# A change to a kernel

A Trainium2 kernel in raw Bass. Each change is traced through the code before it is run; then its result is given, and at the end why.

## The inputs

From the reference program:

~~~python
D_MODEL = 1024
BATCH = 1
SEQ = 256
DEPTH = 2
DEC_BATCH = 1
DEC_SEQ = 256
PAST_LEN = 128
CHUNK = 128
A_GROUPS = 8
A_WIDTH = D_MODEL
A_GROUP_DIM = A_WIDTH // A_GROUPS
B_HEADS = 8
B_HEAD_DIM = D_MODEL // (2 * B_HEADS)
B_WIDTH = B_HEADS * 2 * B_HEAD_DIM
Q_BLOCK = 128
ATTN_SCALE = B_HEAD_DIM ** -0.5
N_BUCKETS = 32
MAX_DIST = 128
D_FF = 2816
CONV_W = 3
EPS = 1e-6
SPLITS = (A_WIDTH, 2 * A_WIDTH, 2 * A_WIDTH + B_WIDTH, 2 * A_WIDTH + 2 * B_WIDTH,
          2 * A_WIDTH + 3 * B_WIDTH, 2 * A_WIDTH + 3 * B_WIDTH + D_MODEL)
IN_COLS = 2 * A_WIDTH + 3 * B_WIDTH + 2 * D_MODEL
kernel_name = "hybrid_sgu_diffattn_encoder"
_drawn_inputs = setup_inputs
def setup_inputs(seed: int = 0) -> dict:
    key = jax.random.key(seed)
    ks = jax.random.split(key, 20)
    f32 = jnp.float32
    nrm = lambda k, shape, scale: jax.random.normal(k, shape, f32) * scale
    return {
        "x_prompt": nrm(ks[0], (BATCH, SEQ, D_MODEL), 1.0),
        "x_sample": nrm(ks[1], (DEC_BATCH, DEC_SEQ, D_MODEL), 1.0),
        "rel_bias": nrm(ks[2], (N_BUCKETS, B_HEADS), 0.5),
        "g_mix": 1.0 + nrm(ks[3], (DEPTH, D_MODEL), 0.02),
        "w_in": nrm(ks[4], (DEPTH, D_MODEL, IN_COLS), D_MODEL ** -0.5),
        "sgu_g": 1.0 + nrm(ks[5], (DEPTH, A_WIDTH), 0.02),
        "sgu_w": nrm(ks[6], (DEPTH, A_GROUPS, CHUNK, CHUNK), 0.5 * CHUNK ** -0.5),
        "sgu_b": 1.0 + nrm(ks[7], (DEPTH, A_GROUPS, CHUNK), 0.1),
        "lam_qk": nrm(ks[8], (DEPTH, 4, B_HEAD_DIM), 0.1),
        "sub_g": 1.0 + nrm(ks[9], (DEPTH, 2 * B_HEAD_DIM), 0.02),
        "w_br": nrm(ks[10], (DEPTH, 2, A_WIDTH, D_MODEL), A_WIDTH ** -0.5),
        "w_out": nrm(ks[11], (DEPTH, D_MODEL, D_MODEL), D_MODEL ** -0.5),
        "g_ffn": 1.0 + nrm(ks[12], (DEPTH, D_MODEL), 0.02),
        "w_up": nrm(ks[13], (DEPTH, D_MODEL, 2 * D_FF), D_MODEL ** -0.5),
        "conv_w": nrm(ks[14], (DEPTH, CONV_W, 2 * D_FF), CONV_W ** -0.5),
        "conv_b": nrm(ks[15], (DEPTH, 2 * D_FF), 0.02),
        "w_down": nrm(ks[16], (DEPTH, D_FF, D_MODEL), D_FF ** -0.5),
        "g_final": 1.0 + nrm(ks[17], (D_MODEL,), 0.02),
    }
def setup_inputs(seed=0):
    import zlib
    import numpy as np
    out = dict(_drawn_inputs(seed))
    spreads = {}
    factors = {'sgu_g': 8.0, 'sub_g': 5.281, 'g_ffn': 3.088, 'conv_b': 2.908, 'g_final': 2.869}
    for name, (base, spread) in spreads.items():
        noise = np.random.default_rng([zlib.crc32(name.encode()), seed]).standard_normal(out[name].shape)
        drawn = base * np.exp(spread * noise) if base else spread * noise
        out[name] = __import__('jax').numpy.asarray(drawn.astype(out[name].dtype))
    for name, factor in factors.items():
        out[name] = (out[name] * factor).astype(out[name].dtype)
    return out
~~~

## The kernel

This version passes the check below. Parts that the changes do not touch are left out, as marked.

~~~python
import math
import numpy as np
import concourse.bass as bass
from concourse import mybir
F32 = mybir.dt.float32
F32R = mybir.dt.float32r
ALU = mybir.AluOpType
ACT = mybir.ActivationFunctionType
AX = mybir.AxisListType
LN_EXP = "natural_log_exp_and_others"
P = 128
D_MODEL = 1024
KT = D_MODEL // P
SEQ = 256
REQS = 2
N = REQS * SEQ
# ... lines 17 to 20 left out
D_FF = 2816
FT = D_FF // P
# ... lines 23 to 27 left out
CW = 256
PAIRS = D_MODEL // CW
FSLOT = D_FF // CW
# ... lines 31 to 37 left out
S_O = S_M2 + 2 * PAIRS
S_F = S_O + PAIRS
S_D = S_F + 2 * FSLOT
SLOTS = S_D + 3 * PAIRS
NS = 8
S_S = S_F + NS
SZ = S_D - S_S
PLAIN = SLOTS - SZ
HALVES = 2 * PLAIN
UNITS = 4 * HEADS
assert SLOTS % 2 == 0 and NS % 2 == 0
def nth(s):
    assert s < S_S or s >= S_D
    return s if s < S_S else s - SZ
# ... lines 52 to 67 left out
def bucket_onehot():
    f = np.float32
    half = N_BUCKETS // 2
    exact = half // 2
    rel = np.arange(-(SEQ - 1), SEQ)
# ... lines 73 to 77 left out
def encoder_kernel(nc, x_prompt, x_sample, rel_bias, g_mix, w_in, sgu_g, sgu_w, sgu_b, lam_qk, sub_g,
# ... lines 79 to 82 left out
    bias_rows = nc.dram_tensor("bias_rows", [HEADS, 2 * SEQ], F32, kind="Internal")
# ... lines 84 to 125 left out
    x_res = sb("x_res", 135, [P, KT, N])
    u_t = sb("u_t", 151, [P, KT, N])
    bias_t = sb("bias_t", 167, [P, HEADS, 3 * P])
    logit = [sb(f"logit{i}", 179 + 2 * i, [P, 2, SEQ]) for i in range(2)]
    attn = [sb(f"attn{i}", 183 + i, [P, SEQ]) for i in range(2)]
    attn_t = [sb(f"attn_t{i}", 185 + 2 * i, [P, 2, SEQ]) for i in range(2)]
# ... lines 132 to 155 left out
    conv = [sb(f"conv{i}", 195 + 2 * i, [P, REQS, SEQ]) for i in range(2)]
    act = [sb(f"act{i}", 131 + 2 * i, [P, REQS, SEQ]) for i in range(2)]
    g_f32 = sb("g_f32", 151, [P, FT, N])
    h = [sb(f"h{j}", kb, [P, 4, N]) for j, kb in enumerate((159, 183))]
    h_t = sb("h_t", 167, [P, 4, 4, SEQ])
    h_low = sb("h_low", 135, [P, KT, N], F32R)
    h_set = sb("h_set", 87, [P, 11, 4, SEQ], F32R)
    s234 = [sb(f"s234_{i}", kb, [P, 12, P]) for i, kb in enumerate((66, 60, 167))]
    m5 = [sb(f"m5_{i}", 72 + i, [P, SEQ]) for i in range(2)]
# ... lines 165 to 176 left out
    buckets = sb("buckets", 157, [N_BUCKETS, 2 * SEQ - 1])
# ... lines 178 to 180 left out
    bias_v = sb("bias_v", 187, [HEADS, 2 * SEQ])
# ... lines 182 to 206 left out
    log_ok, rms_ok = sem("log_ok"), sem("rms_ok")
# ... lines 208 to 226 left out
    conv1_ok, conv0_ok, conv2_ok = sem("conv1_ok"), sem("conv0_ok"), sem("conv2_ok")
    rms_p_ok, h_ok, h_t_ok = sem("rms_p_ok"), sem("h_ok"), sem("h_t_ok")
    h_hi_ok, h_lo_vector, h_lo_pool = sem("h_hi_ok"), sem("h_lo_vector"), sem("h_lo_pool")
    staged, s_add, s_hi, s_lo, s1_low = sem("staged"), sem("s_add"), sem("s_hi"), sem("s_lo"), sem("s1_low")
    block_done, seeded, block_sum = sem("block_done"), sem("seeded"), sem("block_sum")
    spilled2, reloaded2 = sem("spilled2"), sem("reloaded2")
    act_ok, gated_ok, g_hi_ok, g_lo_ok = sem("act_ok"), sem("gated_ok"), sem("g_hi_ok"), sem("g_lo_ok")
    x_in = [[sem(f"x_in{part}{r}") for r in range(REQS)] for part in range(3)]
# ... lines 235 to 250 left out
    X_PARTS = (slice(0, 2 * P), slice(2 * P, 4 * P), slice(4 * P, 8 * P))
# ... lines 252 to 259 left out
    def turn_of(l, p, o):
        return (o + 2) % 4 if (l, p) == (0, 0) else o
    def par_cols(l, b, n):
        return bank[TRANS][:, 2 * P * l + P * b:2 * P * l + P * b + n]
    def evac_n(l, e):
        return l * EVACS + (e + 1)
    def slot_evac(s, half):
        return 2 * nth(s) + half
    def down_evac(pair, half):
        return 2 * nth(S_D) + 2 * pair + half
    def proj_n(l, s, half, off=0):
        return l * HALVES + off + (2 * nth(s) + half + 1)
    def low_n(l, s, off=0):
        return l * PLAIN + off + nth(s) + 3
    def h_block(j, n):
        return h[j][:, :, SEQ * n:SEQ * (n + 1)]
    def tap(j, ab, t):
        c = C_CONV + (2 * j + ab) * FT + t
        return par[:, c:c + 1]
    def conv_n(l, z, half):
        return l * 2 * (2 * FSLOT) + 2 * (NS + z) + half + 1
# ... lines 281 to 286 stand in the diff
    H_VECTOR, H_POOL = (0, 1, 2, 3), (4, 5, 6)
    H_AT = (0, 1, 3, 5, 6, 8, 9)
    def h_source(q):
        return {0: lambda: h_block(0, 0), 3: lambda: h_block(1, 0), 5: lambda: h_block(1, 1)}[q]() if q in (0, 3, 5) \
            else h_t[:, {1: 0, 2: 1, 4: 2, 6: 3}[q], :, :]
    def h_hi(q):
        return h_set[:, H_AT[q], :, :]
    def h_lo(q):
        if q in (0, 3, 5):
            return h_low[:, 4 * (q > 0):4 * (q > 0) + 4, SEQ * (q == 5):SEQ * (q == 5) + SEQ]
        return h_set[:, H_AT[q] + 1, :, :]
    def half_out(z, half):
        b = 3 * (z % 2)
        return banks[:, b:b + 2, 0:SEQ] if half == 0 else banks[:, b + 2, :].rearrange("p (r n) -> p r n", r=REQS)
    def region(z, r):
        at = 3 * (z % 2)
        b, c = {"c11": (at, 0), "c12": (at + 1, 0), "c21": (at + 2, 0), "c22": (at + 2, 1), "m5": (6, 0)}[r]
        return banks[:, b, SEQ * c:SEQ * (c + 1)]
    def s_temp(z):
        return 2 if z == 0 else z % 2
# ... lines 307 to 328 left out
    def _(sp):
# ... lines 330 to 342 left out
        for r in range(REQS):
            sp.wait_ge(x_in[1][r], 16)
        load_x(2)
        for l in range(DEPTH):
            def load(s, src, off=0, n=8):
                if S_S <= s - 2 < S_D:
                    sp.wait_ge(s_add, 4 * (l * SZ + s - 2 - S_S) + 4)
                    sp.wait_ge(s_lo, 4 * (l * SZ + s - 2 - S_S) + 4)
# ... lines 351 to 365 left out
            for p in range(PAIRS):
                for n in range(4):
# ... lines 368 to 381 left out
                    if (p, n) == (0, 2):
# ... lines 383 to 385 left out
                        sp.dma_start(x_spill.ap(), x_res[:, :, :]).then_inc(spilled, 16)
                        sp.dma_start(sgu_raw[:, :, :], mixing_w).then_inc(sguw_in, 16)
                    if (p, n) == (1, 0):
                        sp.wait_ge(sguw_t, l * 2 + 2)
                        sp.wait_ge(bias_out, 16)
                        toeplitz = bass.AP(bias_rows, 0, [[1, P], [2 * SEQ, HEADS], [1, 3 * P]])
# ... lines 392 to 401 left out
              .then_inc(sgu_in, 16)
            sp.dma_start(sbias_b[:, :, :].rearrange("p g t -> p (g t)"), sbias_row)\
              .then_inc(sgu_in, 16)
            for j in range(1, PAIRS):
                load(S_M1, block_of(w_in, j * CW + COL_GB), off=2 * j)
                load(S_M1 + 1, block_of(br, j * CW, (KT, KT)), off=2 * j)
            for j in range(0, PAIRS):
                load(S_M2, block_of(w_in, j * CW + COL_GA), off=2 * j)
                load(S_M2 + 1, block_of(br, j * CW), off=2 * j)
            sp.wait_ge(ya_lo_ok, l * 8 + 8)
            sp.dma_start(x_res[:, :, :], x_spill.ap()).then_inc(reloaded, 16)
            for j in range(0, PAIRS // 2):
                for n in range(2):
                    load(S_O + n, block_of(w_out, (2 * j + n) * CW), off=2 * j)
            for i in range(0, FSLOT):
                load(S_F + 2 * i, block_of(w_up, i * CW))
                load(S_F + 2 * i + 1, block_of(w_up, i * CW + D_FF))
                if i == 0:
                    sp.wait_ge(evacuated, evac_n(l, slot_evac(S_F - 1, 1)))
                    sp.wait_ge(reloaded2, 16 * l)
# ... lines 422 to 427 stand in the diff
                    for n in range(2):
                        for c, kt in enumerate(DCH):
                            s = S_D + 6 * j + 3 * n + c
                            load(s, block_of(w_down, (2 * j + n) * CW, kt), n=kt[1])
                            if s == S_D + 1:
                                reload()
            else:
                for g in range(2):
                    for c, (k0, n) in enumerate(OCH):
                        s = S_D + 6 * g + c
                        if s < S_D + 2:
                            sp.wait_ge(s_add, 4 * (l * SZ + s - 2 - S_S) + 4)
                            sp.wait_ge(s_lo, 4 * (l * SZ + s - 2 - S_S) + 4)
                        else:
                            sp.wait_ge(lo_vector, low_n(l, s - 2))
                            sp.wait_ge(lo_pool, low_n(l, s - 2))
                        sp.dma_start(raw[s % 2][:, 0:2 * n, :].rearrange("p (k two) c -> p k (two c)", two=2),
                                     w_down[l].rearrange("(t p) c -> p t c", p=P)[:, k0:k0 + n, g * 2 * CW:(g + 1) * 2 * CW])\
                          .then_inc(raw_in[s % 2], 16)
                        if s == S_D + 1:
# ... lines 448 to 451 left out
        sp.wait_ge(spilled2, 16 * DEPTH)
# ... lines 453 to 459 left out
    def _(pool):
# ... lines 461 to 475 left out
        for part, done in ((slice(0, 4), first_lo), (slice(4, 8), lo_pool)):
# ... lines 477 to 479 left out
        for l in range(DEPTH):
            def split(s, off=0, n=8):
                p_ = s % 2
                pool.wait_ge(hi_split, 2 * (l * PLAIN + off) + 2 * (nth(s) + 1))
                for k in range(kd(s), n):
                    last = nc.gpsimd.tensor_tensor(w_lo[p_][:, k, :], raw[p_][:, k, :], f32(w_hi[p_][:, k, :]), ALU.subtract)
                last.then_inc(lo_pool, 1)
# ... lines 487 to 511 left out
            def operand_lo(q):
                pool.wait_ge(h_hi_ok, l * 7 + H_ACT.index(q) + 1)
                if q == 5:
                    pool.wait_ge(spilled2, 16 * l + 16)
                    pool.wait_ge(h_t_ok, l * 4 + 4)
                nc.gpsimd.tensor_tensor(h_lo(q), h_source(q), f32(h_hi(q)), ALU.subtract).then_inc(h_lo_pool, 1)
            def block_lo(z, n):
                Z, p = l * SZ + z, z % 2
# ... lines 520 to 526 left out
            for s in range(S_F + 2, S_S):
# ... lines 528 to 532 left out
            for z in range(1, SZ):
# ... lines 534 to 550 left out
    def _(sc):
        def norm_operands(norm, m, ready, scale):
            sc.wait_ge(evacuated, ready)
            nc.scalar.activation(xg_hi[:, m, :], x_res[:, m, :], ACT.Identity, scale=scale).then_inc(xg_hi_ok, 1)
# ... lines 555 to 558 left out
            nc.scalar.activation(sq[m % 2][:, :], x_res[:, m, :], ACT.Square).then_inc(sq_ok, 1)
        def split_slot(l, s, off=0, n=8, free=True):
            sc.wait_ge(raw_in[s % 2], (l * SLOTS + off) * 8 + 16 * (s // 2 + 1))
            if S_S <= s - 2 < S_D:
                sc.wait_ge(block_done, 7 * (l * SZ + s - 2 - S_S) + 7)
            elif free:
# ... lines 565 to 570 left out
        def norm_rms(norm):
# ... lines 572 to 575 left out
            nc.scalar.activation(rms[:, :], ln_buf[:, :], ACT.Exp, scale=-0.5).then_inc(rms_ok, 1)
        def first_hi(m):
            sc.wait_ge(setup_t, m + 1)
            nc.scalar.activation(xg_hi[:, m, :], x_bank(m)[:, :], ACT.Identity, scale=gain_in0[:, m:m + 1]).then_inc(xg_hi_ok, 1)
# ... lines 580 to 594 left out
        for m in KEPT_ACT:
            sc.wait_ge(xg_lo_ok, m + 1)
            nc.scalar.activation(x_res[:, m, :], x_bank(m)[:, :], ACT.Copy).then_inc(x_kept_act, 1)
        sc.wait_ge(bias_v_ok, 1)
        nc.scalar.dma_start(bias_rows.ap()[:, 0:2 * SEQ - 1], bias_v[:, 0:2 * SEQ - 1]).then_inc(bias_out, 16)
# ... lines 600 to 611 left out
        for l in range(DEPTH):
            if l:
                nc.scalar.preload_act_table_set(LN_EXP)
            def split(s, off=0, n=8, free=True):
                split_slot(l, s, off, n, free)
            def qk_hi(p, o):
# ... lines 618 to 624 left out
                for m in range(2):
                    rows = slice(64 * m, 64 * m + 64)
                    last = nc.scalar.activation(dst[rows, m, :], t[rows, :], ACT.Copy)
                last.then_inc(qk_hi_ok, 1)
                if o >= 2:
                    for m in range(2):
                        rows, other = slice(64 * m, 64 * m + 64), slice(64 - 64 * m, 128 - 64 * m)
                        last = nc.scalar.activation(dst[other, m, :], t[rows, :], ACT.Copy)
                    last.then_inc(k_dup_ok, 1)
            def k_copy(p, half):
                h = 2 * p + half
                sc.wait_ge(qk_lo_vector, l * 16 + 4 * p + (turn_of(l, p, 2 + half) + 1))
                for m in range(2):
                    rows, other = slice(64 * m, 64 * m + 64), slice(64 - 64 * m, 128 - 64 * m)
# ... lines 639 to 687 left out
            def attention_window(r, i):
# ... lines 689 to 698 left out
                elif r + 1 < PAIRS:
# ... lines 700 to 793 left out
                                         merged[half][:, :], ACT.Copy).then_inc(m_hi_ok, 1)
            for n in range(PAIRS):
                split(S_O + n + 1)
                for half in range(2):
                    m = 2 * n + half
                    norm_operands(2 * l + 1, m, evac_n(l, slot_evac(S_O + n, half)), par[:, C_FFN + m:C_FFN + m + 1])
            def operand_hi(q):
                if q in (0, 3, 5):
                    sc.wait_ge(h_ok, l * KT + (4 if q == 0 else 8))
                else:
                    sc.wait_ge(h_t_ok, l * 4 + {1: 1, 2: 2, 4: 3, 6: 4}[q])
                nc.scalar.activation(h_hi(q), h_source(q), ACT.Copy).then_inc(h_hi_ok, 1)
            def conv_centre(n, half):
                ab, i = n % 2, n // 2
                sc.wait_ge(evacuated, evac_n(l, slot_evac(S_F + n, half)))
                if ab == 0 and i:
                    sc.wait_ge(gated_ok, (l * FSLOT + i - 1) * 2 + half + 1)
                if ab:
                    sc.wait_ge(act_ok, (l * FSLOT + i) * 2 + half + 1)
                nc.scalar.activation(conv[half][:, :, :], up_bank(n, half).rearrange("p (r n) -> p r n", r=REQS), ACT.Identity,
# ... lines 814 to 824 stand in the diff
            def block_hi(z, n):
                Z, p = l * SZ + z, z % 2
                t = s_temp(z)
                out, src = ((a1_hi[p][:, :, :], raw[p][:, :, 0:P]), (s1_hi[p][:, :, :], stage_bank()),
                            (s234_hi[t][:, :, :], s234[t][:, :, :]), (a22_hi[p][:, :, :], raw[p][:, 4:8, P:2 * P]))[n]
                if n == 0:
                    sc.wait_ge(raw_in[p], l * SLOTS * 8 + 16 * ((S_S + z) // 2 + 1))
                    if z < 2:
                        sc.wait_ge(proj_done, proj_n(l, S_S + z - 2, 1))
                    else:
# ... lines 835 to 840 stand in the diff
                if z >= 2 and n == 1:
                    sc.wait_ge(block_sum, 2 * (Z - 2) + 2)
                if n == 0 and z == 0:
                    sc.wait_ge(conv2_ok, conv_n(l, -2, 1))
                if n == 2 and z == 0:
                    sc.wait_ge(conv2_ok, conv_n(l, -1, 0))
                sc.wait_ge(block_done, 7 * Z + n + 1)
                out = (region(z, "c12"), m5[z % 2][:, :], region(z, "c21"))[n]
                nc.scalar.activation(out, region(z, ("c11", "m5", "c12")[n]), ACT.Copy).then_inc(seeded, 1)
            def block_centre(z, half):
                Z, ab, i = l * SZ + z, z % 2, (NS + z) // 2
                if half == 0:
# ... lines 853 to 894 stand in the diff
                if z:
                    for half in range(2):
                        block_centre(z - 1, half)
                seed(z, 0)
                if z < SZ - 1:
                    block_hi(z + 1, 0)
                    seed(z, 1)
                    block_hi(z + 1, 1)
                    block_hi(z + 1, 2)
                else:
                    seed(z, 1)
                    split(S_D, n=DCH[0][1] if l < DEPTH - 1 else 2 * OCH[0][1])
                    gated_hi(0)
                seed(z, 2)
                if z < SZ - 1:
                    block_hi(z + 1, 3)
                else:
                    for t in (1, 2):
                        gated_hi(t)
                if z % 2:
                    for half in range(2):
                        gelu(i, half)
                if z < SZ - 2:
                    stage(z + 2)
            for t in range(3, 5):
                gated_hi(t)
            for half in range(2):
                block_centre(SZ - 1, half)
# ... lines 923 to 925 left out
            for t in range(8, FSLOT):
# ... lines 927 to 966 left out
    def _(ve):
# ... lines 968 to 974 left out
        def low_sum(norm):
            ve.wait_ge(sum_hi_ok, norm)
            nc.vector.tensor_tensor(sum_lo[:, :], sq_sum[:, :], f32(sum_hi[:, :]), ALU.subtract).then_inc(sum_lo_ok, 1)
        def split_x(norm, m, ready, gain):
            ve.wait_ge(evacuated, ready)
            ve.wait_ge(xg_hi_ok, norm * KT + (m + 1))
            nc.vector.scalar_tensor_tensor(xg_lo[:, m, :], x_res[:, m, :], gain, f32(xg_hi[:, m, :]),
                                           ALU.mult, ALU.subtract).then_inc(xg_lo_ok, 1)
# ... lines 983 to 987 left out
        def first_lo_part(m):
            ve.wait_ge(xg_hi_ok, m + 1)
            nc.vector.scalar_tensor_tensor(xg_lo[:, m, :], x_bank(m)[:, :], gain_in0[:, m:m + 1],
                                           f32(xg_hi[:, m, :]), ALU.mult, ALU.subtract).then_inc(xg_lo_ok, 1)
        def keep_x(m):
            nc.vector.tensor_copy(x_res[:, m, :], x_bank(m)[:, :]).then_inc(x_kept, 1)
        first_weights(slice(0, 2), first_raw_in[0], first_hi_ok)
        first_weights(slice(2, 4), first_raw_in[1], hi_split)
        ve.wait_ge(table_t, 1)
        nc.vector.tensor_copy(bias_v[:, 0:2 * SEQ - 1], bank[3][0:HEADS, 0:2 * SEQ - 1]).then_inc(bias_v_ok, 1)
        for m in range(2):
            first_lo_part(m)
        first_weights(slice(4, 8), raw_in[0], hi_split)
# ... lines 1001 to 1012 left out
        for t in range(TOK):
            diag = nc.vector.tensor_scalar(sq_sum[:, t * P:(t + 1) * P], ident[:, :], x_ssq[:, t:t + 1], None, ALU.mult)
        diag.then_inc(sum_ok, KT - 1)
        def first_parameters():
# ... lines 1017 to 1021 left out
            for layer in range(DEPTH):
                nc.vector.tensor_tensor(lam_pr[:, layer], pairs[:, layer, :, 0, :], pairs[:, layer, :, 1, :], ALU.mult)\
# ... lines 1024 to 1026 left out
        def first_lambda():
# ... lines 1028 to 1036 left out
            for layer in range(DEPTH):
                nc.vector.tensor_scalar(par_all[:, layer, C_SUBS:C_SUBS + 1], par_all[:, layer, C_SUB:C_SUB + 1],
                                        1.0 - lam_init(layer), None, ALU.mult).then_inc(lam_ok, 1)
            ve.wait_ge(lam_ok, 3 * DEPTH)
        for l in range(DEPTH):
# ... lines 1042 to 1046 left out
            def split(s, off=0):
                p_ = s % 2
                ve.wait_ge(hi_split, 2 * (l * PLAIN + off) + (2 * nth(s) + 1))
                nc.vector.tensor_tensor(w_lo[p_][:, 0:kd(s), :], raw[p_][:, 0:kd(s), :], f32(w_hi[p_][:, 0:kd(s), :]),
                                        ALU.subtract).then_inc(lo_vector, 1)
            def qk_lo(p, o):
# ... lines 1053 to 1055 left out
                for m in range(2):
                    rows, other = slice(64 * m, 64 * m + 64), slice(64 - 64 * m, 128 - 64 * m)
# ... lines 1058 to 1060 left out
            def evac_round(p, place_n, half):
# ... lines 1062 to 1065 left out
                if n < 2:
                    if p == 0 and turn_of(l, p, 2 * n + half) == 0:
                        ve.wait_ge(rms_ok, 2 * l + 1)
# ... lines 1069 to 1073 left out
                    elif n == 0 and p:
                        ve.wait_ge(k_dup_ok, l * HEADS + 2 * p + (half - 1))
                    nc.vector.tensor_tensor(qk_f32[half][:, :], b[:, :], rms[:, :], ALU.mult).then_inc(evacuated, 1)
                if n == 3:
# ... lines 1078 to 1083 left out
                    for t in (2 * half, 2 * half + 1):
                        dst = va[:, p - 1:p + 1, t, :] if p % 2 else v_tok[p // 2][:, :, t, :]
                        nc.vector.tensor_scalar(dst, bank[t][:, :].rearrange("p (two c) -> p two c", two=2), rms_col[:, t:t + 1], None, ALU.mult)\
                          .then_inc(evacuated, 1)
            def softmax_in(r, i):
# ... lines 1089 to 1094 left out
                rel = bias_t[:, head:head + 1, last:last - SEQ if last >= SEQ else None:-1].to_broadcast([P, 2, SEQ])
                nc.vector.scalar_tensor_tensor(
                    logit[i % 2][:, :, :], bank[LOGIT + i % 2][:, :].rearrange("p (m k) -> p m k", m=2),
                    ATTN_SCALE, rel, ALU.mult, ALU.add).then_inc(biased, 1)
# ... lines 1099 to 1101 left out
            def softmax_out(r, i):
# ... lines 1103 to 1107 left out
                nc.vector.scalar_tensor_tensor(map_ratio[i % 2][:, :], inv[:, 1:2], par[:, C_LAM:C_LAM + 1],
                                               exp_sum[i % 2][:, 0:1], ALU.mult, ALU.mult).then_inc(ratio_ok, 1)
# ... lines 1110 to 1112 left out
                nc.vector.scalar_tensor_tensor(attn[i % 2][:, :], logit[i % 2][:, 1, :], map_ratio[i % 2][:, :],
                                               logit[i % 2][:, 0, :], ALU.mult, ALU.add).then_inc(attn_ok, 1)
            def head_scale(h):
                ve.wait_ge(head_rms_ok, l * HEADS + h + 1)
                inv = map_inv[:, h % 2, :, 0:1]
                nc.vector.tensor_tensor(inv, inv, head_rms[:, :].unsqueeze(2), ALU.mult).then_inc(head_wt_ok, 1)
# ... lines 1119 to 1121 left out
                nc.vector.tensor_tensor(head_o[:, :].rearrange("p (t d) -> p t d", t=4),
                                        bank[HEAD][:, :].rearrange("p (t d) -> p t d", t=4),
                                        inv.to_broadcast([P, 4, P]), ALU.mult).then_inc(head_o_ok, 1)
# ... lines 1125 to 1134 left out
            def head_lo(h):
                ve.wait_ge(yb_hi_ok, l * HEADS + h + 1)
                turned_head = head_f[:, h, :] if h < HEADS - 1 else bank[TRANS][:, :]
                nc.vector.scalar_tensor_tensor(yb_lo[:, h, :], turned_head, par[:, C_SUBS:C_SUBS + 1],
                                               f32(yb_hi[:, h, :]), ALU.mult, ALU.subtract).then_inc(yb_lo_ok, 1)
            for i in range(8):
# ... lines 1141 to 1146 left out
                if l and i == 0:
                    low_sum(2 * l)
# ... lines 1149 to 1159 left out
            for r in range(PAIRS):
                if r == 0:
                    softmax_in(0, 0)
                for i in range(8):
# ... lines 1164 to 1176 left out
                    elif r + 1 < PAIRS:
# ... lines 1178 to 1193 left out
                    else:
                        s, half = S_U + i // 2, i % 2
                        ve.wait_ge(proj_done, proj_n(l, s, half))
                        nc.vector.tensor_tensor(u_t[:, i, :], bank[2 * (s % 2) + half][:, :], rms[:, :], ALU.mult)\
# ... lines 1198 to 1204 left out
            def spatial_gating(j, last_head=False):
# ... lines 1206 to 1209 left out
                for t in range(TOK):
                    nc.vector.scalar_tensor_tensor(
                        va_n[:, t, :], va[:, bass.ds(j, 1), t, :].rearrange("p a c -> p (a c)"), va_rms[:, t:t + 1],
                        gain_b[:, bass.ds(j * CW, CW)], ALU.mult, ALU.mult).then_inc(va_n_ok, 1)
                split(S_M1 + 1, off=2 * j)
                for half in range(2):
                    ve.wait_ge(evacuated, evac_n(l, slot_evac(S_M1 - 1, half)) + 4 * j)
                    ve.wait_ge(proj_done, proj_n(l, S_M1, half, 4 * j))
                    nc.vector.tensor_tensor(gate[half][:, :], bank[half][:, :], rms[:, :], ALU.mult)\
# ... lines 1219 to 1231 left out
                for half in range(2):
                    ve.wait_ge(mix_b_ok, l * 8 + 2 * j + (half + 1))
                    nc.vector.tensor_tensor(mix[half][:, :], mix[half][:, :], tile(u_t, half), ALU.mult)\
# ... lines 1235 to 1239 left out
                for half in range(2):
                    ve.wait_ge(proj_done, proj_n(l, S_M1 + 1, half, 4 * j))
                    ve.wait_ge(gate_ok, l * 16 + 2 * j + (half + 1))
                    nc.vector.tensor_tensor(tile(half_m, half), bank[2 + half][:, :], gate[half][:, :], ALU.mult)\
# ... lines 1244 to 1247 left out
            with ve.Fori(0, PAIRS) as j:
# ... lines 1249 to 1251 left out
                for half in range(2):
                    ve.wait_ge(evacuated, evac_n(l, slot_evac(S_M2 - 1, half)) + 4 * j)
                    ve.wait_ge(proj_done, proj_n(l, S_M2, half, 4 * j))
                    nc.vector.tensor_tensor(gate[half][:, :], bank[half][:, :], rms[:, :], ALU.mult)\
                      .then_inc(evacuated, 1)
                split(S_M2 + 2, off=2 * j)
                for half in range(2):
                    ve.wait_ge(proj_done, proj_n(l, S_M2 + 1, half, 4 * j))
                    ve.wait_ge(gate_ok, l * 16 + 8 + 2 * j + (half + 1))
                    nc.vector.tensor_tensor(merged[half][:, :], bank[2 + half][:, :], gate[half][:, :], ALU.mult)\
                      .then_inc(evacuated, 1)
                    ve.wait_ge(evacuated, evac_n(l, slot_evac(S_M2 + 1, half)) + 4 * j)
                    nc.vector.tensor_tensor(merged[half][:, :], merged[half][:, :], tile(half_m, half), ALU.add)\
                      .then_inc(merged_ok, 1)
                for half in range(2):
                    ve.wait_ge(m_hi_ok, l * 8 + 2 * j + (half + 1))
                    nc.vector.tensor_tensor(tile(m_lo, half), merged[half][:, :], f32(tile(m_hi, half)), ALU.subtract)\
                      .then_inc(m_lo_ok, 1)
            ve.wait_ge(reloaded, l * 16 + 16)
            for n in range(PAIRS):
                split(S_O + n + 1)
                for half in range(2):
                    m, s = 2 * n + half, S_O + n
                    ve.wait_ge(proj_done, proj_n(l, s, half))
                    nc.vector.tensor_tensor(x_res[:, m, :], bank[2 * (s % 2) + half][:, :], x_res[:, m, :], ALU.add)\
                      .then_inc(evacuated, 1)
                    split_x(2 * l + 1, m, evac_n(l, slot_evac(s, half)), par[:, C_FFN + m:C_FFN + m + 1])
            def conv_count(ab, i, half):
                return (l * FSLOT + i) * 4 + 2 * ab + half + 1
            def evacuate(n, half):
                ve.wait_ge(proj_done, proj_n(l, S_F + n, half))
                nc.vector.tensor_tensor(up_bank(n, half), up_bank(n, half), rms[:, :], ALU.mult).then_inc(evacuated, 1)
            def normalise(m):
# ... lines 1285 to 1303 stand in the diff
                    ve.wait_ge(h_ok, l * KT + 8)
                    nc.vector.tensor_tensor(out, h_block(0, 1), h_block(0, 0), ALU.subtract).then_inc(h_t_ok, 1)
                if n == 1:
                    ve.wait_ge(h_t_ok, 4 * l + 1)
                    nc.vector.tensor_tensor(out, h_block(1, 1), h_t[:, 0, :, :], ALU.subtract).then_inc(h_t_ok, 1)
                if n == 2:
                    nc.vector.tensor_tensor(out, h_block(1, 1), h_block(0, 1), ALU.subtract).then_inc(h_t_ok, 1)
                if n == 3:
                    ve.wait_ge(h_t_ok, 4 * l + 2)
                    nc.vector.tensor_tensor(out, h_block(1, 0), h_t[:, 1, :, :], ALU.subtract).then_inc(h_t_ok, 1)
            def operand_lo(q):
                ve.wait_ge(h_hi_ok, l * 7 + H_ACT.index(q) + 1)
                if q in (0, 3):
                    ve.wait_ge(spilled2, 16 * l + 16)
                nc.vector.tensor_tensor(h_lo(q), h_source(q), f32(h_hi(q)), ALU.subtract).then_inc(h_lo_vector, 1)
            def block_adds(z):
                Z, r, t = l * SZ + z, raw[z % 2], s_temp(z)
                a11, a12, a22 = r[:, 0:4, 0:P], r[:, 4:8, 0:P], r[:, 4:8, P:2 * P]
                s2, s3, s4 = s234[t][:, 0:4, :], s234[t][:, 4:8, :], s234[t][:, 8:12, :]
# ... lines 1323 to 1329 stand in the diff
                    ve.wait_ge(s_hi, 4 * (Z - 2) + 3)
                    ve.wait_ge(s_lo, 4 * (Z - 2) + 3)
                nc.vector.tensor_tensor(s3, a11, stage_bank(), ALU.subtract).then_inc(s_add, 1)
                nc.vector.tensor_tensor(stage_bank(), stage_bank(), a22, ALU.add).then_inc(s_add, 1)
                ve.wait_ge(s_add, 4 * Z + 2)
                nc.vector.tensor_tensor(s2, stage_bank(), a11, ALU.subtract).then_inc(s_add, 1)
                ve.wait_ge(s_add, 4 * Z + 3)
                nc.vector.tensor_tensor(s4, a12, s2, ALU.subtract).then_inc(s_add, 1)
            def block_low(z):
                Z, p = l * SZ + z, z % 2
                ve.wait_ge(s_hi, 4 * Z + 2)
                nc.vector.tensor_tensor(s1_lo[p][:, :, :], stage_bank(), f32(s1_hi[p][:, :, :]), ALU.subtract).then_inc(s1_low, 1)
            def block_sums(z):
                Z = l * SZ + z
                ve.wait_ge(seeded, 3 * Z + 3)
                ve.wait_ge(block_done, 7 * Z + 5)
                nc.vector.tensor_tensor(region(z, "c22"), region(z, "c21"), m5[z % 2][:, :], ALU.add).then_inc(block_sum, 1)
                ve.wait_ge(block_done, 7 * Z + 6)
                nc.vector.tensor_tensor(region(z, "c12"), region(z, "c12"), m5[z % 2][:, :], ALU.add).then_inc(block_sum, 1)
            def gated_lo(t):
# ... lines 1350 to 1400 stand in the diff
            if l == DEPTH - 1:
                def out_sum(g, t):
                    cols = slice(2 * CW * g, 2 * CW * (g + 1))
                    if g == 0:
                        ve.wait_ge(proj_done, proj_n(l, S_D + 5, t // 2))
                    else:
                        ve.wait_ge(out_done, t + 1)
                    nc.vector.tensor_tensor(y_tok[:, t, cols], bank[OUT_BANK[g][t]][:, :], x_tk[:, t, cols], ALU.add)                      .then_inc(y_add_ok, 1)
                def turn_residual(a):
                    if a == 0:
                        ve.wait_ge(block_done, 7 * DEPTH * SZ)
                        ve.wait_ge(reloaded2, 16 * DEPTH)
                    for c in range(4):
                        src = x_res[32 * a:32 * a + 32, :, :].rearrange("f m (t c q) -> f m t c q", t=TOK, c=4)[:, :, :, c, :]
                        dst = x_tk[32 * c:32 * c + 32, :, :].rearrange("q t (m a f) -> q m t a f", m=KT, a=4)[:, :, :, a, :]
                        last = nc.vector.transpose(dst, src)
                    last.then_inc(x_tk_ok, 1)
                for n in range(2, 12):
                    split(S_D + n)
                    if n <= 5:
# ... lines 1421 to 1425 left out
                    if n == 9:
                        ve.wait_ge(gain_in, 16)
                        ve.wait_ge(y_sq_ok, TOK)
                        for t in range(TOK):
                            nc.vector.tensor_tensor(y_tok[:, t, 0:2 * CW], y_tok[:, t, 0:2 * CW],
                                                    gain_fin[:, 0:2 * CW], ALU.mult).then_inc(y_gain_ok, 1)
                break
            for j in range(PAIRS):
# ... lines 1434 to 1439 left out
                for half in range(2):
                    m = 2 * j + half
                    ve.wait_ge(proj_done, proj_n(l, S_D + 3 * j + 2, half))
                    nc.vector.tensor_tensor(x_res[:, m, :], bank[2 * (j % 2) + half][:, :], x_res[:, m, :], ALU.add)\
                      .then_inc(evacuated, 1)
                    split_x(2 * l + 2, m, evac_n(l, down_evac(j, half)), par[:, C_NEXT + m:C_NEXT + m + 1])
        def out_last(t):
            ve.wait_ge(y_rms_ok, t + 1)
            nc.vector.scalar_tensor_tensor(y_tok[:, t, 2 * CW:4 * CW], y_tok[:, t, 2 * CW:4 * CW], y_rms[:, t:t + 1],
                                           gain_fin[:, 2 * CW:4 * CW], ALU.mult, ALU.mult).then_inc(y_ok[0], 1)
# ... lines 1450 to 1457 left out
    def _(pe):
# ... lines 1459 to 1473 left out
        def turn_part(part, tiles, between=None):
            for r in range(REQS):
# ... lines 1476 to 1478 left out
                for m in tiles:
                    for t in (2 * r, 2 * r + 1):
                        last = turn_x(t, m)
                    if r == REQS - 1:
# ... lines 1483 to 1486 left out
        nc.tensor.matmul(bank[3][0:HEADS, 0:2 * SEQ - 1], table[:, :], buckets[:, :], start=True, stop=True).then_inc(table_t, 1)
        first_wide = [w[:, :, :].rearrange("p (k two) c -> p k (two c)", two=2) for w in (w_hi[0], w_hi[1], w_lo[0], w_lo[1])]
        def first_values():
# ... lines 1490 to 1510 left out
            for r in range(REQS):
# ... lines 1512 to 1544 left out
        for l in range(DEPTH):
# ... lines 1546 to 1549 left out
            def product(out, s, half, x_hi, x_lo, kt, k0=0, first=True, last=True, before_k=None, k_pool=None):
                cols, w = slice(half * P, (half + 1) * P), s % 2
# ... lines 1552 to 1574 left out
            def token_half(s, half):
# ... lines 1576 to 1581 left out
                for t in (2 * half, 2 * half + 1):
                    cols = slice(t * P, (t + 1) * P)
# ... lines 1584 to 1600 left out
            def logits(r, i):
# ... lines 1602 to 1611 left out
                q0 = req * SEQ + qt * P
                for m in range(2):
                    for k_part in (k_hi, k_lo):
                        mm = nc.tensor.matmul(bank[LOGIT + i % 2][:, m * SEQ:(m + 1) * SEQ], q_st[h][:, m, q0:q0 + P],
                                              k_part[h][:, m, req * SEQ:(req + 1) * SEQ],
# ... lines 1617 to 1627 left out
            def values(a):
# ... lines 1629 to 1635 left out
                elif a:
# ... lines 1637 to 1649 left out
            for n in range(4):
                for half in range(2):
                    if (l, n, half) == (0, 0, 0):
                        first_values()
                    elif (l, n) == (0, 1):
                        second_values(half)
                    elif kind(l, 0, n) < 2:
                        feature_half(S_R + n, half, xg_hi, xg_lo,
                                     before_k=x_ready(2 * l) if n + half == 0 else None)
                    elif l:
# ... lines 1660 to 1668 left out
                    if l and (n, half) == (1, 0):
                        pe.wait_ge(rms_ok, 2 * l + 1)
# ... lines 1671 to 1683 left out
            for r in range(PAIRS):
                for i in range(8):
# ... lines 1686 to 1698 left out
                    elif r + 1 < PAIRS:
# ... lines 1700 to 1718 left out
            for heads in (range(HEADS - 1), range(HEADS - 1, HEADS)):
                for half in range(2):
# ... lines 1721 to 1730 left out
                    cols = slice(half * P, (half + 1) * P)
# ... lines 1732 to 1758 left out
            feature_half(S_F, 0, xg_hi, xg_lo, before_k=x_ready(2 * l + 1))
            feature_half(S_F, 1, xg_hi, xg_lo)
            sum_partitions(2 * l + 1)
            for half in range(2):
                feature_half(S_F + 1, half, xg_hi, xg_lo)
            for n in range(2, NS):
                for half in range(2):
                    if n > 2:
                        pe.wait_ge(conv2_ok, conv_n(l, n - 3 - NS, half))
                    feature_half(S_F + n, half, xg_hi, xg_lo, out=up_bank(n, half))
            def blocks(z):
                Z, p, t = l * SZ + z, z % 2, s_temp(z)
# ... lines 1771 to 1780 left out
                def operand(q):
                    if z == 0 and q in H_VECTOR:
                        pe.wait_ge(h_lo_vector, 4 * l + H_VECTOR.index(q) + 1)
                    elif z == 0:
                        pe.wait_ge(h_lo_pool, 3 * l + H_POOL.index(q) + 1)
                if z < 2:
                    pe.wait_ge(conv2_ok, conv_n(l, z - 2, z))
                else:
                    pe.wait_ge(conv2_ok, conv_n(l, z - 2, 1))
# ... lines 1790 to 1811 left out
            for z in range(SZ):
# ... lines 1813 to 1815 left out
            with pe.Fori(0, PAIRS // 2) as jj:
                for jn in range(2):
                    for c, (k0, n) in enumerate(DCH):
                        s = S_D + 3 * jn + c
                        split_ready(s, 6 * jj)
                        for half in range(2):
                            if c == 0:
                                pe.wait_ge(conv2_ok, conv_n(l, SZ - 2 + jn, 1))
# ... lines 1824 to 1829 left out
        for g in range(2):
            for c, (k0, n) in enumerate(OCH):
# ... lines 1832 to 1836 left out
                for t in range(TOK):
                    cols, out = slice(t * P, (t + 1) * P), bank[OUT_BANK[g][t]]
                    if (g, c, t) in ((0, 0, 0), (1, 0, 0)):
                        pe.wait_ge(conv2_ok, conv_n(l, SZ - 2 + g, 1))
# ... lines 1841 to 1851 left out
                    elif t % 2:
# ... lines 1853 to 1856 left out
_OUTS = [((1, SEQ, D_MODEL), "float32"), ((1, SEQ, D_MODEL), "float32")]
# ... lines 1858 to 1871 left out
~~~

## The check

Each version is built for the chip and then run in the instruction-level simulator with its race detector on. The run must end, and the outputs must be finite and agree with the reference within bounds. A version can fail by a data race, a semaphore race, a deadlock, NaN or inf, wrong values, a read of memory that it has not written, or a refusal by the build. The simulator fills memory that was never written with NaN and refuses most reads of bytes that still belong to an earlier tile.

## Change 1, to the kernel above

~~~diff
--- before.py
+++ after.py
@@ -281,6 +281,8 @@
     def up_bank(n, half):
         return bank[2 * (n % 3) + half]
     STAGE = 7
+    def conv_of(z, half):
+        return conv[half][:, :, :] if z % 2 == 0 or z < 0 else x_res[:, 2 * half:2 * half + 2, SEQ:2 * SEQ]
     def stage_bank():
         return bank[STAGE].rearrange("p (k c) -> p k c", k=4)
     H_ACT = (0, 3, 5, 1, 2, 4, 6)
@@ -422,6 +424,7 @@
                     sp.dma_start(x_spill2.ap(), x_res[:, :, :]).then_inc(spilled2, 16)
             def reload():
                 sp.wait_ge(block_done, 7 * (l + 1) * SZ)
+                sp.wait_ge(gated_ok, (l + 1) * FSLOT * 2)
                 sp.dma_start(x_res[:, :, :], x_spill2.ap()).then_inc(reloaded2, 16)
             if l < DEPTH - 1:
                 for j in range(0, PAIRS // 2):
@@ -814,11 +817,14 @@
                                      bias=tap(3, ab, 2 * i + half), scale=tap(1, ab, 2 * i + half)).then_inc(conv1_ok, 1)
             def gelu(i, half):
                 sc.wait_ge(conv2_ok, (l * FSLOT + i) * 4 + (half + 1))
+                if l + i:
+                    sc.wait_ge(gated_ok, (l * FSLOT + i - 1) * 2 + (half + 1))
                 nc.scalar.activation(act[half][:, :, :], conv[half][:, :, :], ACT.Gelu_apprx_tanh).then_inc(act_ok, 1)
             def stage(z):
                 sc.wait_ge(raw_in[z % 2], l * SLOTS * 8 + 16 * ((S_S + z) // 2 + 1))
                 if z == 0:
                     sc.wait_ge(h_ok, l * KT + KT)
+                    sc.wait_ge(spilled2, 16 * l + 16)
                 else:
                     sc.wait_ge(s1_low, l * SZ + z)
                 nc.scalar.activation(stage_bank(), raw[z % 2][:, 0:4, P:2 * P], ACT.Copy).then_inc(staged, 1)
@@ -835,6 +841,8 @@
                         sc.wait_ge(block_done, 7 * (Z - 2) + 7)
                 if n in (1, 2):
                     sc.wait_ge(s_add, 4 * Z + 2 + n)
+                if n == 2 and z == 0:
+                    sc.wait_ge(h_lo_pool, l * 3 + 3)
                 nc.scalar.activation(out, src, ACT.Copy).then_inc(s_hi, 1)
             def seed(z, n):
                 Z = l * SZ + z
@@ -853,42 +861,42 @@
                     sc.wait_ge(block_sum, 2 * Z + 2)
                 else:
                     sc.wait_ge(block_done, 7 * Z + 7)
-                if ab == 0:
+                if ab or z == 0:
                     sc.wait_ge(gated_ok, (l * FSLOT + i - 1) * 2 + half + 1)
-                if ab:
-                    sc.wait_ge(act_ok, (l * FSLOT + i) * 2 + half + 1)
-                nc.scalar.activation(conv[half][:, :, :], half_out(z, half), ACT.Identity,
+                else:
+                    sc.wait_ge(act_ok, (l * FSLOT + i - 1) * 2 + half + 1)
+                if z == 1:
+                    sc.wait_ge(spilled2, 16 * l + 16)
+                nc.scalar.activation(conv_of(z, half), half_out(z, half), ACT.Identity,
                                      bias=tap(3, ab, 2 * i + half), scale=tap(1, ab, 2 * i + half)).then_inc(conv1_ok, 1)
             def gated_hi(t):
                 sc.wait_ge(gated_ok, (l * FSLOT + t) * 2 + 2)
                 sc.wait_ge(block_done, 7 * (l * SZ + SZ - 1) + (1, 2, 2, 3, 3, 4, 5, 5, 6, 7, 7)[t])
                 nc.scalar.activation(g_hi[:, 2 * t:2 * t + 2, :], g_f32[:, 2 * t:2 * t + 2, :], ACT.Copy).then_inc(g_hi_ok, 2)
             for n in range(NS):
-                if n < NS - 1:
-                    split(S_F + n + 1)
                 if n == 0:
+                    split(S_F + 1)
                     round_sum(2 * l + 1)
                     nc.scalar.preload_act_table_set(LN_EXP)
                     norm_rms(2 * l + 1)
                     nc.scalar.activation(bank[HEAD][:, :], ln_buf[:, :], ACT.Exp, scale=-0.5).then_inc(rms_p_ok, 1)
-                if n == NS - 1:
-                    stage(0)
                 for half in range(2):
                     conv_centre(n, half)
                     if n % 2 == 0:
                         gelu(n // 2, half)
-                    if n == 3 and half == 0:
-                        for q in H_ACT[0:3]:
-                            operand_hi(q)
-                    if n == 4 and half == 0:
-                        for q in H_ACT[3:5]:
-                            operand_hi(q)
-                    if n == 4 and half == 1:
-                        for q in H_ACT[5:7]:
-                            operand_hi(q)
-                    if n == NS - 1 and half == 0:
-                        for b in range(4):
-                            block_hi(0, b)
+                    for q in H_ACT[{(3, 0): slice(0, 3), (3, 1): slice(3, 5), (4, 0): slice(5, 7)}.get((n, half), slice(0, 0))]:
+                        operand_hi(q)
+                    if half == 0:
+                        if n == 0:
+                            split(S_F + 2)
+                        if n == NS - 2:
+                            stage(0)
+                        if n == NS - 1:
+                            for b in range(4):
+                                block_hi(0, b)
+                    elif n < NS - 2:
+                        if n:
+                            split(S_F + n + 2)
             stage(1)
             for z in range(SZ):
                 i = (NS + z - 1) // 2
@@ -1285,19 +1293,22 @@
                 ve.wait_ge(rms_p_ok, l + 1)
                 nc.vector.scalar_tensor_tensor(h[m // 4][:, m % 4, :], x_res[:, m, :], par[:, C_FFN + m:C_FFN + m + 1],
                                                bank[HEAD][:, :], ALU.mult, ALU.mult).then_inc(h_ok, 1)
-            def convolve(ab, i, half, u):
-                c, k, t = conv[half], conv_count(ab, i, half), 2 * i + half
+            def convolve(z, half, u):
+                n = NS + z
+                c, k, t, ab = conv_of(z, half), conv_count(n % 2, n // 2, half), 2 * (n // 2) + half, n % 2
                 ve.wait_ge(conv1_ok, k)
                 nc.vector.scalar_tensor_tensor(c[:, :, 1:SEQ], u[:, :, 0:SEQ - 1], tap(0, ab, t),
                                                c[:, :, 1:SEQ], ALU.mult, ALU.add).then_inc(conv0_ok, 1)
                 ve.wait_ge(conv0_ok, k)
                 nc.vector.scalar_tensor_tensor(c[:, :, 0:SEQ - 1], u[:, :, 1:SEQ], tap(2, ab, t),
                                                c[:, :, 0:SEQ - 1], ALU.mult, ALU.add).then_inc(conv2_ok, 1)
-                if ab:
-                    ve.wait_ge(conv2_ok, k)
-                    ve.wait_ge(act_ok, (l * FSLOT + i) * 2 + (half + 1))
-                    nc.vector.tensor_tensor(g_f32[:, t, :], act[half][:, :, :].rearrange("p r n -> p (r n)"),
-                                            c[:, :, :].rearrange("p r n -> p (r n)"), ALU.mult).then_inc(gated_ok, 1)
+            def multiply(z, half):
+                n = NS + z
+                k, i = conv_count(1, n // 2, half), n // 2
+                ve.wait_ge(conv2_ok, k)
+                ve.wait_ge(act_ok, (l * FSLOT + i) * 2 + (half + 1))
+                nc.vector.tensor_tensor(g_f32[:, 2 * i + half, :].rearrange("p (r n) -> p r n", r=REQS), act[half][:, :, :],
+                                        conv_of(z, half), ALU.mult).then_inc(gated_ok, 1)
             def h_sum(n):
                 out = h_t[:, n, :, :]
                 if n == 0:
@@ -1323,7 +1334,7 @@
                 ve.wait_ge(staged, Z + 1)
                 if z == 0:
                     ve.wait_ge(h_lo_vector, l * 4 + 4)
-                    ve.wait_ge(h_lo_pool, l * 3 + 3)
+                    ve.wait_ge(h_t_ok, l * 4 + 4)
                 elif z < 3:
                     ve.wait_ge(proj_done, proj_n(l, S_S - 1, 1))
                 else:
@@ -1350,51 +1361,53 @@
                 ve.wait_ge(g_hi_ok, (l * FSLOT + t) * 2 + 2)
                 nc.vector.tensor_tensor(g_lo[:, 2 * t:2 * t + 2, :], g_f32[:, 2 * t:2 * t + 2, :],
                                         f32(g_hi[:, 2 * t:2 * t + 2, :]), ALU.subtract).then_inc(g_lo_ok, 2)
+            split(S_F + 1)
+            low_sum(2 * l + 1)
+            ve.wait_ge(rms_ok, 2 * l + 2)
             for n in range(NS):
-                if n < NS - 1:
-                    split(S_F + n + 1)
-                if n == 0:
-                    low_sum(2 * l + 1)
-                    ve.wait_ge(rms_ok, 2 * l + 2)
                 for half in range(2):
                     evacuate(n, half)
-                    if n == NS - 1 and half == 0:
-                        block_adds(0)
-                    if n == NS - 1 and half == 1:
-                        block_adds(1)
-                    convolve(n % 2, n // 2, half, up_bank(n, half).rearrange("p (r n) -> p r n", r=REQS))
-                    if n == 1:
-                        for m in range(2 * half, 2 * half + 2):
-                            normalise(m)
-                    if n == 2:
-                        for m in range(4 + 2 * half, 6 + 2 * half):
+                    if 1 <= n <= 2:
+                        for m in range(4 * n + 2 * half - 4, 4 * n + 2 * half - 2):
                             normalise(m)
                     if n == 3:
                         for q in range(2 * half, 2 * half + 2):
                             h_sum(q)
                     if n in (4, 5):
                         operand_lo(H_VECTOR[2 * (n - 4) + half])
+                    if half == 0 and n < NS - 1 and n:
+                        split(S_F + n + 1)
+                    if n == NS - 2 and half == 1:
+                        block_adds(0)
                     if n == NS - 1 and half == 0:
                         block_low(0)
+                    if n == NS - 1 and half == 1:
+                        block_adds(1)
+                    convolve(n - NS, half, up_bank(n, half).rearrange("p (r n) -> p r n", r=REQS))
+                    if n % 2:
+                        multiply(n - NS, half)
             block_low(1)
             block_sums(0)
             for z in range(1, SZ):
-                i = (NS + z - 1) // 2
                 if z < SZ - 1:
                     block_adds(z + 1)
                 for half in range(2):
-                    convolve((z - 1) % 2, i, half, half_out(z - 1, half))
+                    convolve(z - 1, half, half_out(z - 1, half))
                     if z < SZ - 1 and half == 0:
                         block_low(z + 1)
                 if z == SZ - 1:
                     split(S_D)
-                    gated_lo(0)
                 block_sums(z)
-            for t in range(1, 4):
+                if z % 2 == 0:
+                    for half in range(2):
+                        multiply(z - 1, half)
+            for t in range(4):
                 gated_lo(t)
             for half in range(2):
-                convolve(1, FSLOT - 1, half, half_out(SZ - 1, half))
+                convolve(SZ - 1, half, half_out(SZ - 1, half))
                 gated_lo(4 + half)
+            for half in range(2):
+                multiply(SZ - 1, half)
             split(S_D + 1)
             for t in range(6, FSLOT):
                 gated_lo(t)
~~~

### Trace

1. Hunks in order.
- `conv_of`: odd z ≥ 0 uses `x_res[:, 2*half:2*half+2, SEQ:2*SEQ]`; every other z uses `conv[half]`.
- `reload` adds a wait for `gated_ok` at (l+1)·22.
- `gelu` waits for the previous `gated_ok`; `stage(0)` waits for `spilled2`.
- `block_hi(0, 2)` waits for `h_lo_pool`.
- `block_centre`: new waits, and it writes `conv_of`.
- ScalarE opening loop: splits, `operand_hi` and `stage(0)` move.
- VectorE: `convolve` loses its product, which becomes `multiply`.
- `block_adds(0)` swaps `h_lo_pool` for `h_t_ok`.
- VectorE loops: splits, normalise, h sums, `block_adds(0)`, products and `gated_lo(0)` move.

2. Constants: FSLOT = 11, NS = 8, SZ = 22 − 8 = 14, so z runs 0..13 and n = 8..21. Layer l ends with `gated_ok` at 22(l+1), the value `reload` awaits.

3. Is the borrowed part of `x_res` free? `x_res` and `h_low` both begin at 135 KB with shape [P, 8, 512]. `h_lo` takes `h_low[:, 0:4, 0:256]` for q = 0, and `[:, 4:8, 0:256]` and `[:, 4:8, 256:512]` for q = 3 and 5. What remains is `[:, 0:4, 256:512]`. The halves take tiles 0:2 and 2:4 of it, so they miss every h_low operand that TensorE still reads. The shape is [P, 2, 256] fp32, as in `conv`, and only free-dimension steps are strided: legal for both engines.

4. Old contents of `x_res`: the spill DMA must have read them, and `if z == 1: sc.wait_ge(spilled2, 16 * l + 16)` covers that before the first odd write. `normalise` reads them on VectorE; `stage(0)` waited for all eight `h_ok` earlier on the same ScalarE queue. New contents: `reload` overwrites them, and the last reader is `multiply(13)`, covered by the full `gated_ok` count.

5. Does that reload wait hang? SP sits after load S_D+1. Before `multiply(13)` VectorE needs `split(S_D)`, `gated_lo(0..5)` and `convolve(13)`; its `split(S_D + 1)` comes later. The printed ScalarE feeders need at most S_D. Three ScalarE lines after `block_centre(13)` are left out. The visible order needs no S_D+2 load, and no cycle is visible.

6. Reuse of `conv[half]`. z = 0, i = 4: the wait is gated index 3, the product of n = 7, which was the last reader. z = 2, i = 5: the wait is `act_ok` index 4; `gelu(4)` read z = 0 after `conv2_ok`. z = 12 waits for act index 9, which is z = 10. Odd: z = 1 waits for gated 3; z = 3 waits for gated 4, the product of z = 1; z = 13, i = 10, waits for gated 9, which is z = 11. In layer 1, n = 0 has no gated wait in `conv_centre`; the last reader of `conv` is now `gelu(10)`, and the `evacuated` wait covers it, since VectorE waited for that gelu's `act_ok` in `multiply(13)` before it evacuates n = 0. All values match.

7. `act[half]` was formerly protected through conv. Now `gelu(i)` waits for gated i−1, and for l = 1, i = 0 this is (11−1)·2+half+1, the previous layer's last product. That replaces the lost order.

8. Block loop cycle? ScalarE z = 3: `block_centre(2)`, then `gelu(5)` needs `multiply(1)`, at the end of VectorE z = 2. That trip needs `stage(3)` (ScalarE z = 1), `block_hi(3, 1)` (z = 2), `block_centre(1)` (z = 2), `seed(2, …)` (z = 2) and `gelu(4)` (z = 1): all earlier. At the end, `gelu(10)` at z = 13 needs gated 9 from VectorE z = 12. `gated_hi(0..4)` needs products through i = 4, long done. The printed `gated_hi(8..10)` come last, and t = 10 is the only one to need `multiply(13)`.

9. Opening loop splits. ScalarE: S_F+1 first, S_F+2 at (0,0), then S_F+3..S_F+7 at (1,1)..(5,1). VectorE: S_F+1 first, S_F+2..S_F+7 at (1,0)..(6,0). Each VectorE split has its `hi_split` from the preceding ScalarE trip; S_F+5 at V(4,0) comes from (3,1). Every slot is split once, before its `evacuate`. `split(S_F + 2)` at (0,0) needs its raw load and S_F's second half to finish, and neither waits for VectorE's opening loop.

10. h operands. ScalarE does q = 0, 3, 5 at (3,0), q = 1, 2 at (3,1), q = 4, 6 at (4,0). `h_sum(0, 1)` runs at V(3,0) and (2, 3) at V(3,1), both before that trip's `convolve`, so h_t counts 1..4 arrive in time. `operand_lo(1)` at V(4,1) awaits h_hi count 4, given at (3,1). None of the conversions is later than before, so pool's consumers gain no new dependency.

11. `stage(0)` at (6,0): raw S_S needs the S_F+6 lows; VectorE gives its own at V(5,0). V(6,1) then runs `block_adds(0)`, with only `conv_centre(6,0)`, `gelu(3,0)` and the stage needed ahead of it. V(7,0) `block_low(0)` needs `block_hi(0, 0..1)`, issued after `conv_centre(7,0)`, whose evacuation precedes. V(7,1) `block_adds(1)` needs `stage(1)`; that follows `conv_centre(7,1)` and needs `s1_low` from V(7,0). No cycle. Bank 7 is outside `up_bank`'s banks 0..5.

12. Dropping `h_lo_pool` from `block_adds(0)`: it writes `s234[2]`, 6 KB at 167..173 KB, over h_t block 0 and half of block 1 (4 KB each). Those are q = 1 and 2, both VectorE lows under `h_lo_vector` 4l+4, which transitively covers their ScalarE conversions. Pool reads q = 4, 6 (175..183) and h[1]. So the write is clear. `s234_hi`'s address is left out; the added wait orders its write after pool's reads. The addresses of `s1_hi` and `s1_lo` are also left out and cannot be checked.

13. `g_f32` covers 151..195 KB, tile t at 151+2t. i = 2 and 3 overwrite h[0] at n = 5, 7; its last low read, q = 0, is at V(4,0), and its sums at n = 3. i = 4 covers 167..171, over `s234[2]`, and is now written at the end of z = 2, after `block_adds(3)` waited for s_hi and s_lo past z = 0. The move makes these writes later, never earlier than their readers.

14. Same-engine reads after writes: `multiply` waits for `conv2_ok` at its own count and for `act_ok`. `convolve` keeps the conv0 wait. `conv_count(n % 2, n // 2, half)` yields the old sequence, so TensorE's `conv2_ok` waits still mean the PSUM halves have been read.

15. Forecast: a pass. The riskiest new access is the odd z convolution in `x_res`; it is closed by disjointness from `h_low`, the `spilled2` wait and the `gated_ok` wait in `reload`. Residual doubt lies in the unseen addresses of `s1_hi`/`s1_lo` and the omitted ScalarE tail.

Verdict before the run: it passes the check (chance of passing: 82 in 100).

### Result

The version passed the check. It also gave the right result on a Trainium2 chip.

## Why change 1 passed

A near version deadlocked:

~~~text
DeadlockException: Deadlock detected!
simulate(): machine quiescent with 17 timeline(s) still parked — deadlock:
  core 0 I-10479: parked on SemWait { wait: SyncWait { sync_type: semaphore, id: 175, ant_name: Some("s_hi"), wait_mode: sem_ge_imm, wait_value: Some(1), wait_reg: None }, receive_overhead_ns: 12 }
  core 0 I-2542: parked on SemWait { wait: SyncWait { sync_type: semaphore, id: 166, ant_name: Some("conv2_ok"), wait_mode: sem_ge_imm, wait_value: Some(14), wait_reg: None }, receive_overhead_ns: 4 }
[cut]
~~~

From that version to this one:

~~~diff
--- before.py
+++ after.py
@@ -890,4 +890,6 @@
                         if n == 0:
                             split(S_F + 2)
+                        if n == NS - 2:
+                            stage(0)
                         if n == NS - 1:
                             for b in range(4):
@@ -896,6 +898,4 @@
                         if n:
                             split(S_F + n + 2)
-                    elif n == NS - 2:
-                        stage(0)
             stage(1)
             for z in range(SZ):
~~~

The place that could most easily have hung is the opening loop at n = 6. In trip (6, 1) VectorE runs `block_adds(0)` before `convolve(n - NS, half, ...)`. `block_adds(0)` opens with `ve.wait_ge(staged, Z + 1)`, so ScalarE must reach `stage(0)` without needing that convolution. This version issues `stage(0)` under `if half == 0`, after `conv_centre(6, 0)` and `gelu(3, 0)`. That gelu needs `conv2_ok` 3·4+1 = 13, from `convolve(-2, 0, ...)`, which VectorE issues a trip earlier.

The near version called `stage(0)` in the half 1 branch, behind `gelu(3, 1)`. In layer 0 that call waits for 3·4+2 = 14, the value in the message. The fourteenth increment is `convolve(-2, 1, ...)`, queued behind `block_adds(0)`, which waits for `stage(0)`: a cycle. The `s_hi` wait for 1 is downstream, since `block_hi(0, 0)` comes at n = 7. The message names no engines; the pairing with ScalarE and VectorE is likely, from the printed waits.

The rule comes from the code and message: an in-order queue must not place a producer behind a wait that needs an instruction queued behind that producer's consumer on another in-order queue.

The reuse of `x_res` is ordered by the `spilled2` and `gated_ok` waits and is disjoint from the printed `h_low` slices.

The trace in hindsight. Step 11 decided it: it placed `stage(0)` at (6,0) and `block_adds(0)` at V(6,1), "with only `conv_centre(6,0)`, `gelu(3,0)` and the stage needed ahead of it", the order the near version broke. It did not recount `conv2_ok` there; the values are 13 for half 0 and 14 for half 1.



Steps 5, 12 and 15 rested on left-out lines: the ScalarE tail after `block_centre(13)` and the addresses of `s234_hi`, `s1_hi` and `s1_lo`. Step 11's raw S_S load condition also lies in unprinted lines. The simulator pass settles these doubts for the check; the reported correct chip run supports the result there.

To carry over. When a staging step is moved between half-trips of two in-order engines' loops, list every wait ahead of it on its own queue, and check that none needs an instruction queued behind the staging step's consumer on the other engine.
